# A change to a kernel

A Trainium2 kernel in Tile for eight cores. Each change is traced through the code before it is run; then its result is given, and at the end why.

## The inputs

From the reference program:

~~~python
D_MODEL = 1024
BATCH = 1
SEQ = 512
DEPTH = 1
ATT_GROUPS = ((128, 1), (512, 4), (2048, 16))
N_ATT_GROUPS = 3
ATT_HEADS_PER_GROUP = 4
ATT_HEAD_DIM = 128
N_ATT_HEADS = N_ATT_GROUPS * ATT_HEADS_PER_GROUP
ATT_GROUP_WIDTH = ATT_HEADS_PER_GROUP * ATT_HEAD_DIM
ATT_BLOCK = 128
ML_HEADS = 8
ML_QK_DIM = 64
ML_V_DIM = 128
ML_QK_WIDTH = ML_HEADS * ML_QK_DIM
ML_V_WIDTH = ML_HEADS * ML_V_DIM
ML_CHUNK = 64
CONV_WIDTH = 4
D_FF = 4 * D_MODEL
N_BUCKETS = 32
MAX_DISTANCE = 2048
N_BRANCHES = 2
EPS = 1e-6
IN_SPLITS = (
    N_ATT_GROUPS * ATT_GROUP_WIDTH,
    N_ATT_GROUPS * ATT_GROUP_WIDTH,
    N_ATT_GROUPS * ATT_GROUP_WIDTH,
    ML_QK_WIDTH,
    ML_QK_WIDTH,
    ML_V_WIDTH,
    ML_V_WIDTH,
    ML_HEADS,
    ML_HEADS,
    N_BRANCHES * D_MODEL,
)
D_IN = sum(IN_SPLITS)
kernel_name = 'hybrid_dilated_attn_mlstm_block'
_drawn_inputs = setup_float32
def setup_float32(seed: int = 0) -> dict:
    key = jax.random.key(0)
    ks = jax.random.split(key, 20)
    f32 = jnp.float32
    def w(k, shape, fan_in, gain=1.0):
        return jax.random.normal(k, shape, f32) * (gain * fan_in ** -0.5)
    def gain_vec(k, shape):
        return 1.0 + 0.02 * jax.random.normal(k, shape, f32)
    gate_bias_offset = jnp.stack([jnp.zeros((ML_HEADS,), f32),
                                  jnp.linspace(3.0, 6.0, ML_HEADS, dtype=f32)])
    return {
        'x': jax.random.normal(ks[0], (BATCH, SEQ, D_MODEL), f32),
        'c': jax.random.normal(ks[1], (BATCH, D_MODEL), f32),
        'w_ada': w(ks[2], (DEPTH, D_MODEL, 6 * D_MODEL), D_MODEL, 0.5),
        'b_ada': 0.02 * jax.random.normal(ks[3], (DEPTH, 6 * D_MODEL), f32),
        'norm1_g': gain_vec(ks[4], (DEPTH, D_MODEL)),
        'norm2_g': gain_vec(ks[5], (DEPTH, D_MODEL)),
        'w_in': w(ks[6], (DEPTH, D_MODEL, D_IN), D_MODEL),
        'b_if': gate_bias_offset + 0.1 * jax.random.normal(ks[7], (DEPTH, 2, ML_HEADS), f32),
        'conv_w': w(ks[8], (DEPTH, CONV_WIDTH, 2 * ML_QK_WIDTH), CONV_WIDTH),
        'conv_b': 0.02 * jax.random.normal(ks[9], (DEPTH, 2 * ML_QK_WIDTH), f32),
        'q_norm_g': gain_vec(ks[10], (DEPTH, ATT_HEAD_DIM)),
        'k_norm_g': gain_vec(ks[11], (DEPTH, ATT_HEAD_DIM)),
        'rel_bias': 0.5 * jax.random.normal(ks[12], (N_BUCKETS, N_ATT_HEADS), f32),
        'mlstm_norm_g': gain_vec(ks[13], (DEPTH, ML_V_WIDTH)),
        'w_att_out': w(ks[14], (DEPTH, ATT_GROUP_WIDTH, D_MODEL), ATT_GROUP_WIDTH),
        'w_ml_out': w(ks[15], (DEPTH, ML_V_WIDTH, D_MODEL), ML_V_WIDTH),
        'w_out': w(ks[16], (DEPTH, D_MODEL, D_MODEL), D_MODEL),
        'w_ff1': w(ks[17], (DEPTH, D_MODEL, D_FF), D_MODEL),
        'w_ff2': w(ks[18], (DEPTH, D_FF, D_MODEL), D_FF),
    }
def setup_float32(seed=0):
    import zlib
    import numpy as np
    out = dict(_drawn_inputs(seed))
    spreads = {}
    factors = {'norm1_g': 8.0,
     'norm2_g': 6.129,
     'conv_b': 64.0,
     'q_norm_g': 8.0,
     'k_norm_g': 8.0,
     'rel_bias': 4.803,
     'mlstm_norm_g': 38.786}
    for name, (base, spread) in spreads.items():
        noise = np.random.default_rng([zlib.crc32(name.encode()), seed]).standard_normal(out[name].shape)
        drawn = base * np.exp(spread * noise) if base else spread * noise
        out[name] = __import__('jax').numpy.asarray(drawn.astype(out[name].dtype))
    for name, factor in factors.items():
        out[name] = (out[name] * factor).astype(out[name].dtype)
    return out
def setup_inputs():
    return {k: jnp.asarray(v).astype(jnp.bfloat16) for k, v in setup_float32(0).items()}
~~~

## The kernel

This version passes the check below.

~~~python
import math
import numpy as np
import ml_dtypes
from concourse import mybir
import concourse.bass as bass
BF = mybir.dt.bfloat16
F32 = mybir.dt.float32
AF = mybir.ActivationFunctionType
OP = mybir.AluOpType
AX = mybir.AxisListType
GROUPS = [list(range(8))]
ALL = ("core_a", "core_b", "hbm")
NEG = -1.0e30
EPS = 1e-6
LAG = 4
O_AQ, O_AK, O_AV, O_MQ, O_MK, O_MV, O_MO, O_MI, O_G = 0, 1536, 3072, 4608, 5120, 5632, 6656, 7680, 7696
def input_shard_spec():
    return {
        "x": (None, ALL, None),
        "c": (None, ALL),
        "w_ada": (None, ALL, None),
        "w_att_out": (None, None, ALL),
        "w_ml_out": (None, None, ALL),
        "w_out": (None, None, ALL),
        "w_ff1": (None, None, ALL),
        "w_ff2": (None, ALL, None),
    }
def _bucket(dist):
    d = np.maximum(dist, 16).astype(np.float32)
    large = 16 + (np.log(d / np.float32(16)) / np.float32(math.log(2048 / 16)) * np.float32(16)).astype(np.int32)
    large = np.minimum(large, 31)
    return np.where(dist < 16, dist, large)
def _onehot():
    oh = np.zeros((33, 1536), np.float32)
    def put(f, delta, dil, ok):
        if ok:
            oh[int(_bucket(np.array(delta * dil))), f] = 1.0
        else:
            oh[32, f] = NEG
    for f in range(1024):
        d = 512 - f
        put(f, d, 1, 0 <= d <= 128)
    for f in range(256):
        d = 128 - f
        put(1024 + f, d, 4, 0 <= d <= 127)
        put(1280 + f, d // 4, 16, 0 <= d <= 127 and d % 4 == 0)
    return oh.astype(ml_dtypes.bfloat16)
def kernel(tc, ins, outs):
    nc = tc.nc
    out = outs[0]
    V, A, P, T, SP = nc.vector, nc.scalar, nc.gpsimd, nc.tensor, nc.sync
    pid = nc.partition_id()
    hh = pid // 2
    pp = pid % 2
    oh_d = nc.inline_tensor(_onehot(), name="oh_const")
    wrow_d = nc.dram_tensor("wrow_scratch", [1536], BF)
    w_in = ins["w_in"][0].rearrange("(k p) c -> p k c", p=128)
    with tc.sbuf_pool(name="dst", bufs=1) as db, \
            tc.sbuf_pool(name="sb", bufs=1) as sb, \
            tc.psum_pool(name="ps", bufs=7) as pp_ps, \
            tc.sbuf_pool(name="rot", bufs=2) as rot:
        def ps(shape, dt=F32, name="ps"):
            return pp_ps.tile(shape, dt, name=name, tag="ps")
        def ps1(shape, name):
            return pp_ps.tile(shape, F32, name=name, tag="px", bufs=1)
        def f32t(name):
            return rot.tile([128, 512], F32, name=name, tag="f32t", bufs=8)
        g1 = db.tile([128, 8, 16], F32, name="g1")
        ug = [db.tile([128, 4, 8, 64], BF, name=f"ug{i}") for i in range(2)]
        xT = db.tile([128, 8, 64], BF, name="xT")
        g2 = db.tile([128, 8, 32], F32, name="g2")
        h_all = [db.tile([128, 8, 256], BF, name=f"h_all{i}") for i in range(2)]
        att_all = [db.tile([128, 8, 128], BF, name=f"att_all{i}") for i in range(2)]
        ym_all = [db.tile([128, 8, 128], BF, name=f"ym_all{i}") for i in range(4)]
        xs_all = [db.tile([128, 8, 128], BF, name=f"xs_all{i}") for i in range(4)]
        ss_all = [db.tile([128, 512], BF, name=f"ss_all{i}") for i in range(2)]
        fr = [db.tile([128, 8, 128], BF, name=f"fr{j}") for j in range(3)]
        og = [db.tile([128, 8, 128], BF, name=f"og{j}") for j in range(3)]
        PIECES = ((0, 64), (64, 96), (96, 128))
        fl = [db.tile([128, 8, hi - lo], BF, name=f"fl{h}") for h, (lo, hi) in enumerate(PIECES)]
        ol = db.tile([128, 8, 128], BF, name="ol")
        dsts = [g1] + ug + [xT, g2] + h_all + att_all + ym_all + xs_all + ss_all + fr + og + fl + [ol]
        cc_cm = tc.collective(replica_groups=GROUPS, shared_outs=[d[:] for d in dsts], sems=len(dsts) + 1)
        cc = cc_cm.__enter__()
        sem_of = {id(d): cc.sems[i] for i, d in enumerate(dsts)}
        def gather(dst, src, pat="R p f -> S p R f"):
            cc.remote_dma_broadcast_einops(dst[:], src, remote_sem=sem_of[id(dst)], repeat=pat, sizes={"b": 8} if pat == SPREAD else None)
            cc.wait_inc(sem_of[id(dst)], 16, acquire=[dst[:]])
        def gather_cols(dst, src, sem, lo, hi):
            cc.remote_dma_broadcast_einops(dst[:, :, lo:hi], src, remote_sem=sem, repeat="R p f -> S p R f")
            cc.wait_inc(sem, 16, acquire=[dst[:, :, lo:hi]])
        SPREAD = "R (q b) f -> S (R q) b f"
        def alltoall(dst, src):
            cc.remote_dma_broadcast_einops(dst[:], src, remote_sem=sem_of[id(dst)], rearrange="R p S f -> S p R f")
            cc.wait_inc(sem_of[id(dst)], 16, acquire=[dst[:]])
        def sigmoid(dst, src):
            V.tensor_scalar(dst, src, -40.0, None, OP.max)
            A.activation(dst, dst, AF.Exp, scale=-1.0)
            A.activation(dst, dst, AF.Ln, bias=1.0)
            A.activation(dst, dst, AF.Exp, scale=-1.0)
        def warm(n):
            pwm = ps1([128, 512], "pwm")
            for _ in range(n):
                T.matmul(pwm[:], lhsT=ones_b[:, 0:128], rhs=ones_b[:], start=True, stop=True)
        ET = mybir.EngineType
        front = tc.manual_schedule(engines={ET.PE, ET.DVE, ET.Activation, ET.Pool, ET.SP})
        front.__enter__()
        ccol = sb.tile([128, 1], BF, name="ccol")
        A.dma_start(out=ccol[:], in_=ins["c"].rearrange("a p -> p a"))
        A.preload_act_table_set("natural_log_exp_and_others")
        xsh = sb.tile([64, 1024], BF, name="xsh")
        SP.dma_start(out=xsh[:], in_=ins["x"][0])
        wada1 = sb.tile([128, 2048], BF, name="wada1", tag="W4")
        wd = SP.dma_start(out=wada1[:], in_=ins["w_ada"][0, :, 0:2048])
        rows = sb.tile([64, 128], BF, name="rows")
        A.dma_start(out=rows[0:8, :], in_=ins["norm1_g"][0].rearrange("(k p) -> k p", p=128))
        A.dma_start(out=rows[16:64, :], in_=ins["b_ada"][0].rearrange("(k p) -> k p", p=128))
        A.dma_start(out=rows[8:16, :], in_=ins["norm2_g"][0].rearrange("(k p) -> k p", p=128))
        chain = [wd]
        def wload(dst, src, after=None):
            i = SP.dma_start(out=dst, in_=src)
            d = after if after is not None else (chain[-LAG] if len(chain) >= LAG else None)
            if d is not None:
                tc.add_manual_dep(i.ins, d.ins.name, mybir.DependencyInfo(mybir.DependencyClass.Sync, mybir.DependencyReason.DATA), reason="pace")
            chain.append(i)
            return i
        wqk = sb.tile([128, 8, 128], BF, name="wqk")
        wload(wqk[:, :, 0:64], w_in[:, :, bass.ds(pid * 64 + O_MQ, 64)])
        wload(wqk[:, :, 64:128], w_in[:, :, bass.ds(pid * 64 + O_MK, 64)])
        relt = sb.tile([32, 12], BF, name="relt")
        SP.dma_start(out=relt[:], in_=ins["rel_bias"][:, :])
        oh = sb.tile([33, 1536], BF, name="oh", tag="O3")
        SP.dma_start(out=oh[:], in_=oh_d[:, :])
        wmm = sb.tile([128, 8, 144], BF, name="wmm")
        SP.dma_start(out=wmm[:, 0:4, 0:128], in_=w_in[:, 0:4, bass.ds(pid * 128 + O_MV, 128)])
        rowb = sb.tile([128, 128], BF, name="rowb")
        V.memset(rowb[:], 0.0)
        bown = sb.tile([128, 2], BF, name="bown")
        V.memset(bown[:], 0.0)
        bif = sb.tile([1, 16], BF, name="bif")
        SP.dma_start(out=rowb[0:1, :], in_=ins["q_norm_g"][:, :])
        SP.dma_start(out=rowb[1:2, :], in_=ins["k_norm_g"][:, :])
        SP.dma_start(out=rowb[2:3, :], in_=ins["mlstm_norm_g"][:, bass.ds(pid * 128, 128)])
        SP.dma_start(out=rowb[3:7, :].rearrange("r (h c) -> r h c", h=2),
                    in_=ins["conv_w"][0].rearrange("r (h c) -> r h c", h=2)[:, :, bass.ds(pid * 64, 64)])
        SP.dma_start(out=rowb[7:8, :].rearrange("r (h c) -> r h c", h=2),
                    in_=ins["conv_b"].rearrange("r (h c) -> r h c", h=2)[:, :, bass.ds(pid * 64, 64)])
        SP.dma_start(out=bif[:], in_=ins["b_if"].rearrange("a b c -> a (b c)"))
        zer = sb.tile([128, 4], F32, name="zer")
        V.memset(zer[:], 0.0)
        ones_b = sb.tile([128, 512], BF, name="ones_b")
        V.memset(ones_b[:], 1.0)
        eps = sb.tile([128, 1], F32, name="eps")
        V.memset(eps[:], EPS)
        ones_f = sb.tile([128, 128], F32, name="ones_f")
        V.memset(ones_f[:], 1.0)
        own1 = sb.tile([128, 1], F32, name="own1")
        V.tensor_copy(own1[:], ones_f[:, bass.ds(pid, 1)])
        tri = sb.tile([128, 128], BF, name="tri")
        V.memset(tri[:], 0.0)
        idb = sb.tile([128, 128], BF, name="idb")
        P.affine_select(idb[:], ones_b[:, 0:128], pattern=[[1, 128]], compare_op=OP.is_equal, fill=0.0, base=0, channel_multiplier=-1)
        idr = sb.tile([128, 128], BF, name="idr")
        P.affine_select(idr[:], ones_b[:, 0:128], pattern=[[1, 128]], compare_op=OP.is_equal, fill=0.0, base=-127, channel_multiplier=1)
        idf = sb.tile([128, 128], F32, name="idf")
        P.affine_select(idf[:], ones_f[:], pattern=[[1, 128]], compare_op=OP.is_equal, fill=0.0, base=0, channel_multiplier=-1)
        warm(6)
        ss = sb.tile([64, 2], F32, name="ss")
        sq = sb.tile([64, 1024], BF, name="sq")
        A.activation(sq[:, 0:512], xsh[:, 0:512], AF.Square, accum_out=ss[:, 0:1])
        V.tensor_tensor_reduce(sq[:, 512:1024], xsh[:, 512:1024], xsh[:, 512:1024], 1.0, 0.0, OP.mult, OP.add, ss[:, 1:2])
        cf = sb.tile([128, 2], F32, name="cf")
        P.tensor_copy(cf[:, 0:1], ccol[:])
        P.tensor_scalar(cf[:, 1:2], cf[:, 0:1], -40.0, None, OP.max)
        P.affine_select(tri[:], tri[:], pattern=[[1, 128]], compare_op=OP.is_ge, fill=-1.0, base=0, channel_multiplier=-1)
        zrow = sb.tile([1, 512], F32, name="zrow")
        P.memset(zrow[:], 0.0)
        cFp = sb.tile([128, 4, 33], F32, name="cFp")
        P.memset(cFp[:], 0.0)
        sel = sb.tile([97, 128], BF, name="sel")
        P.memset(sel[:], 0.0)
        for q in range(4):
            P.memset(sel[32 * q:32 * q + 1, :], 1.0)
        selM = sb.tile([97, 128], BF, name="selM")
        P.memset(selM[:], 0.0)
        for q in range(2):
            P.memset(selM[32 * q:32 * q + 1, :], 1.0)
        relx = sb.tile([33, 3, 1], BF, name="relx")
        P.memset(relx[32:33, :, :], 1.0)
        rs1 = sb.tile([64, 1], F32, name="rs1")
        V.tensor_tensor(rs1[:], ss[:, 0:1], ss[:, 1:2], OP.add)
        A.activation(cf[:, 1:2], cf[:, 1:2], AF.Exp, scale=-1.0)
        A.activation(rs1[:], rs1[:], AF.Ln, scale=1.0 / 1024, bias=eps[0:64, :])
        A.activation(cf[:, 1:2], cf[:, 1:2], AF.Ln, bias=1.0)
        A.activation(rs1[:], rs1[:], AF.Exp, scale=-0.5)
        A.activation(cf[:, 1:2], cf[:, 1:2], AF.Exp, scale=-1.0)
        xn = sb.tile([64, 1024], BF, name="xn")
        V.tensor_scalar(xn[:, 0:512], xsh[:, 0:512], rs1[:], None, OP.mult)
        sc = sb.tile([128, 1], BF, name="sc")
        V.tensor_tensor(sc[:], cf[:, 0:1], cf[:, 1:2], OP.mult)
        V.tensor_scalar(xn[:, 512:1024], xsh[:, 512:1024], rs1[:], None, OP.mult)
        warm(2)
        us = sb.tile([128, 8, 64], BF, name="us")
        pts = []
        def own_tr(h):
            pt = ps([128, 4, 64], BF, "pt")
            for k in range(4):
                T.transpose(pt[:, k, :], xn[:, 512 * h + 128 * k:512 * h + 128 * k + 128], idb[0:64, 0:64])
            pts.append(pt)
        pa = ps([128, 16], F32, "pa")
        for b in range(16):
            T.matmul(pa[:, b:b + 1], lhsT=wada1[:, 128 * b:128 * b + 128], rhs=sc[:], start=True, stop=True)
        own_tr(0)
        own_tr(1)
        a1l = sb.tile([128, 16], F32, name="a1l")
        a1i = V.tensor_copy(a1l[:], pa[:])
        V.tensor_copy(us[:, 0:4, :], pts[0][:])
        gather(g1, a1l[:])
        gather(ug[0], us[:, 0:4, :], "R p k f -> S p k R f")
        ui = A.activation(us[:, 4:8, :], pts[1][:], AF.Copy)
        gather(ug[1], us[:, 4:8, :], "R p k f -> S p k R f")
        lneps = sb.tile([128, 1], F32, name="lneps")
        V.memset(lneps[:], math.log(EPS))
        tiny = sb.tile([128, 1], F32, name="tiny")
        V.memset(tiny[:], 1e-18)
        mean_b = sb.tile([128, 128], BF, name="mean_b")
        V.memset(mean_b[:], 1.0 / 128)
        MF = sb.tile([97, 512], BF, name="MF")
        P.memset(MF[:], 0.0)
        bigm = sb.tile([128, 4, 128], BF, name="bigm")
        P.memset(bigm[:], -NEG)
        P.affine_select(bigm[:], bigm[:], pattern=[[0, 4], [-1, 128]], compare_op=OP.is_gt, fill=0.0, base=0, channel_multiplier=1)
        mqT = sb.tile([128, 512], BF, name="mqT")
        mkT = sb.tile([128, 512], BF, name="mkT")
        P.memset(mqT[64:128, :], 0.0)
        P.memset(mkT[64:128, :], 0.0)
        for t in ss_all:
            P.memset(t[:], 0.0)
        pv = ps([128, 64], BF, "pv")
        T.transpose(pv[:], rows[:], idb[0:64, 0:64])
        vec = sb.tile([128, 64], F32, name="vec")
        V.tensor_copy(vec[:], pv[:])
        pxT = ps([128, 8, 64], BF, "pxT")
        for k in range(8):
            T.transpose(pxT[:, k, :], xsh[:, 128 * k:128 * k + 128], idb[0:64, 0:64])
        warm(8)
        xr = sb.tile([128, 8, 64], BF, name="xr")
        A.activation(xr[:], pxT[:], AF.Copy)
        ada = sb.tile([128, 6, 8], F32, name="ada")
        def ada_finish(lo, hi, src):
            v = ada[:, lo:hi, :].rearrange("p v k -> p (v k)")
            V.tensor_reduce(v, src[:].rearrange("p r f -> p f r"), AX.X, OP.add)
            V.tensor_tensor(v, v, vec[:, 16 + 8 * lo:16 + 8 * hi], OP.add)
        ada_finish(0, 2, g1)
        a1 = sb.tile([128, 8], F32, name="a1")
        V.scalar_tensor_tensor(a1[:], ada[:, 1, :], 1.0, vec[:, 0:8], OP.add, OP.mult)
        for g in range(3):
            V.tensor_copy(relx[0:32, g, :], relt[:, bass.ds(hh + 4 * g, 1)])
        wrow = sb.tile([1, 1536], BF, name="wrow", tag="R3")
        pws = []
        for n, (g, lo, hi) in enumerate(((0, 0, 512), (0, 512, 1024), (1, 1024, 1280), (2, 1280, 1536))):
            pw = ps([1, 512], F32, "pw")
            T.matmul(pw[:, 0:hi - lo], lhsT=relx[:, g, :], rhs=oh[:, lo:hi], start=True, stop=True)
            pws.append((pw, lo, hi))
        for k in range(8):
            v = ug[k // 4][:, k % 4, :, :]
            if k not in (1, 7):
                V.tensor_scalar(v, v, a1[:, k:k + 1], ada[:, 0, k:k + 1], OP.mult, OP.add)
            else:
                A.activation(v, v, AF.Identity, scale=a1[:, k:k + 1], bias=ada[:, 0, k:k + 1])
        wload(wmm[:, :, 128:144], w_in[:, :, O_MI:O_MI + 16], ui)
        wload(wmm[:, 4:8, 0:128], w_in[:, 4:8, bass.ds(pid * 128 + O_MV, 128)], ui)
        wak = [sb.tile([128, 8, 128], BF, name=f"wak{g}") for g in range(3)]
        waq = [sb.tile([128, 8, 128], BF, name=f"waq{g}") for g in range(3)]
        wv0 = sb.tile([128, 8, 128], BF, name="wv0")
        def wk_load(g, after=None):
            wload(wak[g][:], w_in[:, :, bass.ds(hh * 128 + O_AK + 512 * g, 128)], after)
        def wq_load(g, after=None):
            wload(waq[g][:], w_in[:, :, bass.ds(hh * 128 + O_AQ + 512 * g, 128)], after)
        wk_load(0)
        wq_load(0)
        def ut(k, lo=0, hi=8):
            return ug[k // 4][:, k % 4, lo:hi, :].rearrange("p r f -> p (r f)")
        uo = sb.tile([128, 8, 2, 128], BF, name="uo")
        for k in range(8):
            P.tensor_copy(uo[:, k, :, :], ut(k).rearrange("p (i r) -> p r i", r=4)[:, bass.ds(pp * 2, 2), :])
        for n in (1, 2, 3):
            pw, lo, hi = pws[n]
            last_a = A.activation(wrow[:, lo:hi], pw[:, 0:hi - lo], AF.Copy)
        for i in range(2):
            V.tensor_copy(bown[0:1, i:i + 1], bif[:, bass.ds(pid + 8 * i, 1)])
        last_v = V.tensor_copy(wrow[:, 0:512], pws[0][0][:])
        SP.dma_start(out=wrow_d.ap().rearrange("(p f) -> p f", p=1), in_=wrow[:])
        wload(wv0[:], w_in[:, :, bass.ds(hh * 128 + O_AV, 128)])
        alltoall(xT, xr[:])
        warm(1)
        front.__exit__(None, None, None)
        behind = [tc.issue_after(last_v.ins), tc.issue_after(last_a.ins)]
        for b in behind:
            b.__enter__()
        ms = tc.manual_schedule(engines={ET.PE, ET.SP, ET.DVE, ET.Activation})
        ms.__enter__()
        wk_load(1)
        wq_load(1)
        wk_load(2)
        wq_load(2)
        Tb = sb.tile([128, 513], BF, name="Tb")
        SP.dma_start(out=Tb[:], in_=bass.AP(tensor=wrow_d, offset=3 - pp * 2, ap=[[4, 128], [1, 513]]))
        Tb1 = sb.tile([128, 256], BF, name="Tb1")
        for g in (1, 2):
            src = bass.AP(tensor=wrow_d, offset=1024 + 256 * (g - 1) + 1, ap=[[1, 128], [1, 128]])
            SP.dma_start(out=Tb1[:, 128 * (g - 1):128 * g], in_=src)
        wmo = sb.tile([128, 8, 128], BF, name="wmo")
        wload(wmo[:], w_in[:, :, bass.ds(pid * 128 + O_MO, 128)])
        wav = sb.tile([128, 8, 256], BF, name="wav")
        for g in range(2):
            wload(wav[:, :, 128 * g:128 * g + 128], w_in[:, :, bass.ds(hh * 128 + O_AV + 512 * (g + 1), 128)])
        wg = [sb.tile([128, 8, 128], BF, name=f"wg{i}") for i in range(2)]
        for i in range(2):
            wload(wg[i][:], w_in[:, :, bass.ds(pid * 128 + O_G + 1024 * i, 128)])
        wada2 = sb.tile([128, 4096], BF, name="wada2", tag="C8")
        wload(wada2[:], ins["w_ada"][0, :, 2048:6144])
        wmlo = sb.tile([128, 8, 128], BF, name="wmlo")
        wload(wmlo[:], ins["w_ml_out"][0].rearrange("(p k) c -> p k c", p=128))
        wao = sb.tile([128, 4, 128], BF, name="wao")
        wload(wao[:], ins["w_att_out"][0].rearrange("(k p) c -> p k c", p=128))
        wo = sb.tile([128, 8, 128], BF, name="wo")
        wload(wo[:], ins["w_out"][0].rearrange("(p k) c -> p k c", p=128))
        wf1 = sb.tile([128, 8, 512], BF, name="wf1")
        wf2 = sb.tile([128, 4, 1024], BF, name="wf2")
        def wf1_load(lo, hi, after=None):
            wload(wf1[:, lo:hi, :], ins["w_ff1"][0].rearrange("(k p) c -> p k c", p=128)[:, lo:hi, :], after)
        wf1_load(0, 2)
        wf1_load(2, 4)
        def wf2_load(q, after=None):
            wload(wf2[:, q:q + 1, :], ins["w_ff2"][0].rearrange("(k p) c -> p k c", p=128)[:, q:q + 1, :], after)
        pq = ps([128, 512], F32, "pq")
        for k in range(8):
            T.matmul(pq[:], lhsT=wqk[:, k, :], rhs=ut(k), start=(k == 0), stop=(k == 7))
        mv = sb.tile([128, 4, 128], BF, name="mv")
        gl = sb.tile([128, 2, 4], F32, name="gl")
        for j in range(4):
            if j == 2:
                pvb = ps([128, 128], BF, "pvb")
                T.transpose(pvb[:], rowb[:], idb[:])
                vecb = sb.tile([128, 8], F32, name="vecb")
                V.tensor_copy(vecb[:], pvb[:, 0:8])
                bifb = sb.tile([128, 2], F32, name="bifb")
                pb = ps([128, 2], F32, "pb")
                T.matmul(pb[:], lhsT=ones_b[:, 0:128], rhs=bown[:], start=True, stop=True)
                V.tensor_copy(bifb[:], pb[:])
                qg = sb.tile([128, 1], F32, name="qg")
                V.tensor_scalar(qg[:], vecb[:, 0:1], 128 ** -0.5, None, OP.mult)
                cv = f32t("cv")
                A.activation(cv[:], pq[:], AF.Identity, scale=vecb[:, 6:7], bias=vecb[:, 7:8])
            pj = ps([128, 144], F32, "pj")
            for k in range(8):
                T.matmul(pj[:], lhsT=ut(k, 2 * j, 2 * j + 2), rhs=wmm[:, k, :], start=(k == 0), stop=(k == 7))
            V.tensor_copy(gl[:, :, j:j + 1], pj[:, 128:144].rearrange("p (a b) -> p a b", b=8)[:, :, bass.ds(pid, 1)])
            A.activation(mv[:, j, :], pj[:, 0:128], AF.Copy)
        li = sb.tile([128, 4], F32, name="li")
        V.tensor_scalar(li[:], gl[:, 0, :], bifb[:, 0:1], None, OP.add)
        zf = sb.tile([128, 4], F32, name="zf")
        V.tensor_scalar(zf[:], gl[:, 1, :], bifb[:, 1:2], None, OP.add)
        az = sb.tile([128, 4], F32, name="az")
        A.activation(az[:], zf[:], AF.Abs)
        A.activation(az[:], az[:], AF.Exp, scale=-1.0)
        A.activation(az[:], az[:], AF.Ln, bias=1.0)
        def conv(d):
            V.scalar_tensor_tensor(cv[:, d:512], pq[:, 0:512 - d], vecb[:, 6 - d:7 - d], cv[:, d:512], OP.mult, OP.add)
        conv(1)
        pre = sb.tile([128, 2, 4], F32, name="pre")
        V.scalar_tensor_tensor(pre[:, 0, :], zf[:], 0.0, az[:], OP.min, OP.subtract)
        V.tensor_tensor_scan(pre[:, 1, :], pre[:, 0, :], zer[:], 0.0, OP.add, OP.add)
        preb = sb.tile([128, 2, 2, 4], BF, name="preb")
        V.tensor_copy(preb[:, 0], pre[:])
        V.tensor_tensor(preb[:, 1], pre[:], preb[:, 0], OP.subtract)
        conv(2)
        conv(3)
        def uown(k):
            return uo[:, k, :, :].rearrange("p r i -> p (r i)")
        kg = vecb[:, 1:2]
        kh, qh = [None] * 3, [None] * 3
        def proj(w, pt, n, lo=0, hi=8):
            for k in range(lo, hi):
                T.matmul(pt, lhsT=w[:, k, :], rhs=ut(k) if n == 512 else uown(k), start=(k == 0), stop=(k == 7))
            return pt
        def square(s2, pt):
            A.activation(s2, pt, AF.Square)
        def rnorm(s2, n, pr=None):
            pr = ps([128, 512], F32, "pr") if pr is None else pr
            T.matmul(pr[:, 0:n], lhsT=mean_b[:], rhs=s2[:, 0:n], start=True, stop=True)
            r = f32t("rn")
            A.activation(r[:, 0:n], pr[:, 0:n], AF.Ln, bias=eps[:])
            A.activation(r[:, 0:n], r[:, 0:n], AF.Exp, scale=-0.5)
            return r
        def kfin(g, pt, r):
            n = 512 if g == 0 else 256
            kh[g] = sb.tile([128, n], BF, name=f"kh{g}")
            V.scalar_tensor_tensor(kh[g][:], pt, kg, r, OP.mult, OP.mult)
        def qfin(g, pt, r):
            qh[g] = sb.tile([128, 256], BF, name=f"qh{g}")
            v = [t.rearrange("p (r i) -> p r i", r=2) for t in (qh[g][:], pt, r)]
            V.scalar_tensor_tensor(v[0][:, :, ::-1], v[1], qg[:], v[2], OP.mult, OP.mult)
        def s2t():
            return rot.tile([128, 512], BF, name="s2")
        s2a = s2t()
        b0 = ps([128, 512], F32, "pk")
        b1 = ps([128, 512], F32, "pk")
        pk0 = proj(wak[0], b0[:], 512)
        square(s2a[:], pk0)
        s2b = s2t()
        pq0 = proj(waq[0], b1[:, 0:256], 256)
        square(s2b[:, 0:256], pq0)
        pF = ps([128, 4], F32, "pF")
        for i in range(2):
            T.matmul(pF[:], lhsT=tri[:], rhs=preb[:, i, 0, :], start=(i == 0), stop=False)
            T.matmul(pF[:], lhsT=ones_b[:, 0:128], rhs=preb[:, i, 1, :], start=False, stop=(i == 1))
        V.tensor_copy(cFp[:, :, 32:33], pF[:].rearrange("p (j a) -> p j a", a=1))
        V.tensor_tensor(cFp[:, :, 0:1], li[:].rearrange("p (j a) -> p j a", a=1), cFp[:, :, 32:33], OP.subtract)
        ev = f32t("ev")
        V.tensor_scalar(ev[:], cv[:], -40.0, None, OP.max)
        rk0 = rnorm(s2a, 512)
        v0 = sb.tile([128, 4, 128], BF, name="v0")
        pv0 = ps([128, 4, 128], F32, "pv0")
        rowp = ps([33, 512], F32, "rowp")
        for j in range(4):
            for k in range(8):
                T.matmul(pv0[:, j, :], lhsT=ut(k, 2 * j, 2 * j + 2), rhs=wv0[:, k, :], start=(k == 0), stop=(k == 7))
            if j == 0:
                for i in range(4):
                    T.transpose(rowp[:, 128 * i:128 * i + 128], cFp[:, i, :], idf[:])
        A.activation(ev[:], ev[:], AF.Exp, scale=-1.0)
        A.activation(ev[:], ev[:], AF.Ln, bias=1.0)
        Mr = sb.tile([1, 512], F32, name="Mr")
        V.tensor_tensor_scan(Mr[:], rowp[0:1, :], zrow[:], 0.0, OP.max, OP.max)
        A.activation(MF[0:1, :], Mr[:], AF.Copy)
        A.activation(MF[64:65, :], rowp[32:33, :], AF.Copy)
        kfin(0, pk0, rk0[:])
        V.tensor_tensor(MF[32:33, :], Mr[:], MF[0:1, :], OP.subtract)
        A.activation(ev[:], ev[:], AF.Exp, scale=-1.0)
        V.tensor_tensor(MF[96:97, :], rowp[32:33, :], MF[64:65, :], OP.subtract)
        P.tensor_tensor(mqT[0:64, :], cv[0:64, :], ev[0:64, :], OP.mult)
        V.tensor_copy(v0[:], pv0[:])
        V.tensor_tensor(mkT[0:64, :], cv[64:128, :], ev[64:128, :], OP.mult)
        pk1 = proj(wak[1], b1[:, 256:512], 256)
        square(s2b[:, 256:512], pk1)
        b2 = ps([128, 512], F32, "pk")
        pq1 = proj(waq[1], b2[:, 0:256], 256, 0, 3)
        pM = ps([128, 512], F32, "pM")
        T.matmul(pM[:], lhsT=selM[0:65, :], rhs=MF[0:65, :], start=True, stop=True)
        pMd = ps([128, 512], F32, "pMd")
        T.matmul(pMd[:], lhsT=selM[0:65, :], rhs=MF[0:65, :], start=True, stop=False)
        T.matmul(pMd[:], lhsT=idb[:], rhs=bigm[:].rearrange("p a b -> p (a b)"), start=False, stop=True)
        Dm = sb.tile([128, 4, 512], F32, name="Dm", tag="D8")
        def decay(j):
            A.activation(Dm[:, j, 128 * j:128 * j + 128], pMd[:, 128 * j:128 * j + 128], AF.Exp, scale=-1.0, bias=cFp[:, j, 0:1])
            if j < 3:
                A.activation(Dm[:, j, 128 * j + 128:512], pM[:, 128 * j + 128:512], AF.Exp, scale=-1.0, bias=cFp[:, j, 0:1])
        decay(0)
        r1 = rnorm(s2b, 512)
        s2c = s2t()
        proj(waq[1], pq1, 256, 3, 8)
        pm = ps1([128, 512], "pm")
        T.matmul(pm[:], lhsT=sel[:], rhs=MF[:], start=True, stop=True)
        em = f32t("em")
        V.tensor_scalar(em[:], pm[:], -40.0, None, OP.max)
        qfin(0, pq0, r1[:, 0:256])
        kfin(1, pk1, r1[:, 256:512])
        for j in range(1, 4):
            decay(j)
        pk2 = proj(wak[2], b2[:, 256:512], 256)
        square(s2c[:], b2[:])
        wT = sb.tile([128, 4, 512], BF, name="wT", tag="W4")
        def ml_mm(pS, j, o):
            T.matmul(pS[:, o:o + 512 - 128 * j], lhsT=mkT[:, 128 * j:128 * j + 128], rhs=mqT[:, 128 * j:512], start=True, stop=True)
        def ml_w(pS, j, o):
            V.scalar_tensor_tensor(wT[:, j, 128 * j:512], pS[:, o:o + 512 - 128 * j], 0.125, Dm[:, j, 128 * j:512], OP.mult, OP.mult)
        attT = sb.tile([128, 2, 128], BF, name="attT")
        pe2 = sb.tile([128, 2, 768], BF, name="pe2", tag="O3")
        peT2 = sb.tile([128, 2, 6, 128], BF, name="peT2", tag="R3")
        scores, dgs = [], []
        def att_s0(rr, p0):
            mx = sb.tile([128, 3], F32, name=f"mx{rr}")
            s = sb.tile([128, 768], F32, name=f"s{rr}")
            V.tensor_tensor_reduce(s[:, 0:512], p0[:], Tb[:, 1 - rr:513 - rr], 1.0, NEG, OP.add, OP.max, mx[:, 0:1])
            return s, mx
        def att_scores(rr, s0mx):
            s, mx = s0mx
            V.tensor_tensor_reduce(s[:, 512:768], p1s[:, rr, :], Tb1[:], 1.0, NEG, OP.add, OP.max, mx[:, 1:2])
            V.tensor_scalar(mx[:, 2:3], mx[:, 0:1], mx[:, 1:2], -1.0, OP.max, OP.mult)
            ls = sb.tile([128, 2], F32, name=f"ls{rr}")
            scores.append((s, mx, ls))
        def att_exp(rr):
            s, mx, ls = scores[rr]
            A.activation(pe2[:, rr, :], s[:], AF.Exp, bias=mx[:, 2:3], accum_out=ls[:, 0:1])
        def att_norm(rr):
            ls = scores[rr][2]
            V.reciprocal(ls[:, 1:2], ls[:, 0:1])
        def att_diag(rr):
            ls = scores[rr][2]
            dg = sb.tile([128, 128], BF, name=f"dg{rr}")
            V.tensor_scalar(dg[:], idr[:], ls[:, 1:2], None, OP.mult)
            dgs.append(dg)
        def att_tr(rr):
            dg = dgs[rr]
            pe = pe2[:, rr, :]
            peT = peT2[:, rr, :, :]
            pt0 = ps([128, 512], F32, "pt0")
            for t in range(4):
                T.matmul(pt0[:, 128 * t:128 * t + 128], lhsT=pe[:, 128 * t:128 * t + 128], rhs=dg[:], start=True, stop=True)
            V.tensor_copy(peT[:, 0:4, :].rearrange("p a b -> p (a b)"), pt0[:])
            pt1 = ps([128, 256], F32, "pt1")
            for t in range(2):
                T.matmul(pt1[:, 128 * t:128 * t + 128], lhsT=pe[:, 512 + 128 * t:640 + 128 * t], rhs=dg[:], start=True, stop=True)
            A.activation(peT[:, 4:6, :].rearrange("p a b -> p (a b)"), pt1[:], AF.Copy)
        def att_pv(rr, copy):
            po = ps([128, 128], F32, "po")
            for t in (4, 5, 0, 1, 2, 3):
                lv = v0[:, t, :] if t < 4 else v12[:, rr, 128 * (t - 4):128 * (t - 4) + 128]
                T.matmul(po[:], lhsT=lv, rhs=peT2[:, rr, t, :], start=(t == 4), stop=(t == 3))
            copy(attT[:, rr, :], po[:])
        def s1_mm(rr):
            sl = slice(128 * rr, 128 * rr + 128)
            for g in (1, 2):
                T.matmul(p1s[:, rr, 128 * (g - 1):128 * g], lhsT=qh[g][:, sl], rhs=kh[g][:, sl], start=True, stop=True)
        def s0_mm(rr):
            T.matmul(p0[rr][:], lhsT=qh[0][:, 128 * rr:128 * rr + 128], rhs=kh[0][:], start=True, stop=True)
        s2d = s2t()
        b3 = ps([128, 512], F32, "pk")
        pSa = ps([128, 512], F32, "pS")
        pSb = ps([128, 512], F32, "pS")
        b4 = ps([128, 512], F32, "pr")
        pmo = ps([128, 512], F32, "pmo")
        p0 = [ps([128, 512], F32, "s0") for _ in range(2)]
        p1s = ps([128, 2, 256], F32, "s1")
        pd = ps([128, 512], F32, "pd")
        def pmo_mm(lo, hi):
            for k in range(lo, hi):
                T.matmul(pmo[:], lhsT=wmo[:, k, :], rhs=ut(k), start=(k == 0), stop=(k == 7))
        pq2 = proj(waq[2], b3[:, 0:256], 256)
        square(s2d[:, 0:256], pq2)
        ml_mm(pSa, 0, 0)
        ml_mm(pSb, 1, 128)
        ml_mm(pSb, 3, 0)
        ml_w(pSa, 0, 0)
        pSc = ps1([128, 256], "pSc")
        ml_mm(pSc, 2, 0)
        pmo_mm(0, 1)
        T.matmul(b4[:], lhsT=mean_b[:], rhs=s2c[:], start=True, stop=True)
        T.matmul(b3[:, 256:512], lhsT=mean_b[:], rhs=s2d[:, 0:256], start=True, stop=True)
        r2, r3 = f32t("rn"), f32t("rn")
        A.activation(r2[:], b4[:], AF.Ln, bias=eps[:])
        A.activation(r3[:, 0:256], b3[:, 256:512], AF.Ln, bias=eps[:])
        A.activation(r2[:], r2[:], AF.Exp, scale=-0.5)
        A.activation(r3[:, 0:256], r3[:, 0:256], AF.Exp, scale=-0.5)
        ml_w(pSb, 1, 128)
        ml_w(pSb, 3, 0)
        ml_w(pSc, 2, 0)
        pmo_mm(1, 4)
        s0_mm(0)
        qfin(1, pq1, r2[:, 0:256])
        kfin(2, pk2, r2[:, 256:512])
        qfin(2, pq2, r3[:, 0:256])
        s0a = att_s0(0, p0[0])
        A.activation(em[:], em[:], AF.Exp, scale=-2.0, bias=lneps[:])
        pn = ps1([128, 512], "pn")
        for j in range(4):
            T.matmul(pn[:, 128 * j:512], lhsT=mv[:, j, :], rhs=wT[:, j, 128 * j:512], start=(j == 0), stop=(j == 3))
        for j in range(4):
            T.matmul(pd[:, 128 * j:512], lhsT=ones_b[:, 0:128], rhs=wT[:, j, 128 * j:512], start=(j == 0), stop=(j == 3))
        n2 = sb.tile([128, 512], BF, name="n2")
        A.activation(n2[:], pn[:], AF.Square)
        den = f32t("den")
        A.activation(den[:], pd[:], AF.Square, scale=math.sqrt(EPS))
        pmo_mm(4, 6)
        s1_mm(0)
        s1_mm(1)
        s0_mm(1)
        att_scores(0, s0a)
        att_exp(0)
        s0b = att_s0(1, p0[1])
        att_scores(1, s0b)
        att_exp(1)
        pmo_mm(6, 8)
        pms = ps([128, 512], F32, "pms")
        T.matmul(pms[:], lhsT=mean_b[:], rhs=n2[:], start=True, stop=True)
        emo = f32t("emo")
        v12 = sb.tile([128, 2, 256], BF, name="v12")
        def att_v(rr):
            pv2 = ps([128, 256], F32, "pv2")
            for k in range(8):
                T.matmul(pv2[:], lhsT=uo[:, k, rr, :], rhs=wav[:, k, :], start=(k == 0), stop=(k == 7))
            return pv2
        att_norm(0)
        V.tensor_scalar(emo[:], pmo[:], -40.0, None, OP.max)
        att_diag(0)
        V.tensor_tensor(den[:], den[:], em[:], OP.max)
        pv2a = att_v(0)
        A.activation(v12[:, 0, :], pv2a[:], AF.Copy)
        A.activation(emo[:], emo[:], AF.Exp, scale=-1.0)
        pv2b = att_v(1)
        A.activation(v12[:, 1, :], pv2b[:], AF.Copy)
        att_norm(1)
        V.scalar_tensor_tensor(den[:], den[:], 1e18, pms[:], OP.min, OP.add)
        att_diag(1)
        A.activation(den[:], den[:], AF.Ln, bias=tiny[:])
        att_tr(0)
        A.activation(emo[:], emo[:], AF.Ln, bias=1.0)
        pa2 = ps([128, 32], F32, "pa2")
        for b in range(32):
            T.matmul(pa2[:, b:b + 1], lhsT=wada2[:, 128 * b:128 * b + 128], rhs=sc[:], start=True, stop=True)
        a2l = sb.tile([128, 32], F32, name="a2l")
        V.tensor_copy(a2l[:], pa2[:])
        gather(g2, a2l[:])
        eg_att = sb.tile([128, 512], F32, name="eg_att")
        eg_ml = sb.tile([128, 512], F32, name="eg_ml")
        def gate_mm(i, pg, lo, hi):
            for k in range(lo, hi):
                T.matmul(pg[:], lhsT=wg[i][:, k, :], rhs=ut(k), start=(k == 0), stop=(k == 7))
        pg0 = ps([128, 512], F32, "pg")
        gate_mm(0, pg0, 0, 1)
        att_tr(1)
        gate_mm(0, pg0, 1, 2)
        att_pv(0, lambda o, i: A.activation(o, i, AF.Copy))
        gather(att_all[0], attT[:, 0, :])
        gate_mm(0, pg0, 2, 3)
        V.scalar_tensor_tensor(emo[:], den[:], 0.5, emo[:], OP.mult, OP.add)
        A.activation(emo[:], emo[:], AF.Exp, scale=-1.0)
        att_pv(1, V.tensor_copy)
        gather(att_all[1], attT[:, 1, :])
        HALF = (slice(0, 256), slice(256, 512))
        hT = sb.tile([128, 512], BF, name="hT")
        for h, hs in enumerate(HALF):
            hi_ = V.scalar_tensor_tensor(hT[:, hs], pn[:, hs], vecb[:, 2:3], emo[:, hs], OP.mult, OP.mult)
            gather(h_all[h], hT[:, hs], SPREAD)
        for lo, hi in ((4, 6), (6, 8)):
            wf1_load(lo, hi, hi_)
        def sig2(dst, src, first=HALF):
            groups = (HALF,) if first is HALF else (first, HALF[1:])
            for hs in [hs for g in groups for hs in g]:
                V.tensor_scalar(dst[:, hs], src[:, hs], -40.0, None, OP.max)
            for g in groups:
                for kw in (dict(func=AF.Exp, scale=-1.0), dict(func=AF.Ln, bias=1.0), dict(func=AF.Exp, scale=-1.0)):
                    for hs in g:
                        A.activation(dst[:, hs], dst[:, hs], **kw)
        gate_mm(0, pg0, 3, 8)
        sig2(eg_att, pg0)
        sh2 = sb.tile([128, 8], BF, name="sh2")
        ada_finish(2, 6, g2)
        V.tensor_copy(sh2[:], ada[:, 3, :])
        xTf = xT[:].rearrange("p r f -> p (r f)")
        a2f = sb.tile([128, 8], F32, name="a2f")
        V.scalar_tensor_tensor(a2f[:], ada[:, 4, :], 1.0, vec[:, 8:16], OP.add, OP.mult)
        own = sb.tile([128, 4], F32, name="own")
        V.tensor_copy(own[:, 0:1], ada[:, 2, bass.ds(pid, 1)])
        V.tensor_copy(own[:, 3:4], ada[:, 5, bass.ds(pid, 1)])
        V.tensor_copy(own[:, 2:3], a2f[:, bass.ds(pid, 1)])
        V.tensor_tensor(own[:, 1:2], own[:, 0:1], own[:, 2:3], OP.mult)
        late = sb.tile([128, 16, 128], F32, name="late", tag="D8")
        pg1 = ps([128, 512], F32, "pg")
        gate_mm(1, pg1, 0, 8)
        sig2(eg_ml, pg1, (slice(0, 128), slice(128, 256)))
        g2d = late[:, 1, :]
        V.tensor_scalar(g2d, idf[:], own[:, 3:4], None, OP.mult)
        xTa = sb.tile([128, 512], F32, name="xTa", tag="wqk")
        A.activation(xTa[:], xTf, AF.Copy, scale=own[:, 2:3])
        t2 = f32t("t2")
        def tsl(j):
            return slice(128 * j, 128 * j + 128)
        p2 = ps([128, 512], F32, "pya")
        p2v = p2[:].rearrange("p (q r i) -> p r q i", q=2, r=2)
        for rr in range(2):
            for k in range(4):
                T.matmul(p2v[:, rr], lhsT=wao[:, k, :], rhs=att_all[rr][:, 2 * k:2 * k + 2, :], start=(k == 0), stop=(k == 3))
        t1 = f32t("t1")
        def t1_mul(j):
            V.tensor_tensor(t1[:, tsl(j)].rearrange("p (i r) -> p r i", r=4), p2[:].rearrange("p (r i) -> p r i", r=4)[:, :, 32 * j:32 * j + 32],
                            eg_att[:, tsl(j)].rearrange("p (i r) -> p r i", r=4), OP.mult)
        t1_mul(0)
        t1_mul(1)
        for j in range(4):
            p1 = ps([128, 128], F32, "py")
            for k in range(8):
                T.matmul(p1[:], lhsT=wmlo[:, k, :], rhs=h_all[j // 2][:, k, tsl(j % 2)], start=(k == 0), stop=(k == 7))
            V.tensor_tensor(t2[:, tsl(j)], p1[:], eg_ml[:, tsl(j)], OP.mult)
            ym = sb.tile([128, 128], BF, name=f"ym{j}")
            V.tensor_tensor(ym[:], t1[:, tsl(j)], t2[:, tsl(j)], OP.add)
            if 1 <= j < 3:
                t1_mul(j + 1)
            gather(ym_all[j], ym[:], SPREAD)
        pg2 = ps([128, 128], F32, "pg2")
        T.matmul(pg2[:], lhsT=ones_f[:], rhs=g2d, start=True, stop=True)
        g2o = late[:, 0, :]
        V.tensor_copy(g2o, pg2[:])
        pT = ps([128, 4], F32, "pT")
        def shift_mm(f):
            for k in range(8):
                T.matmul(pT[:, f:f + 1], lhsT=wf1[:, k, 128 * f:128 * f + 128], rhs=sh2[:, k:k + 1], start=(k == 0), stop=(k == 7))
        shift_mm(0)
        shift_mm(1)
        x2 = sb.tile([128, 512], F32, name="x2", tag="waq0")
        x2t = sb.tile([128, 4, 128], F32, name="x2t", tag="wak2")
        x2q = sb.tile([128, 512], BF, name="x2q")
        ssl = sb.tile([1, 2, 2, 256], BF, name="ssl", tag="wak1")
        def outproj(j):
            pw2 = ps([128, 128], F32, "pw2")
            for k in range(8):
                T.matmul(pw2[:], lhsT=wo[:, k, :], rhs=ym_all[j][:, k, :], start=(k == 0), stop=(k == 7))
            xs = sb.tile([128, 128], BF, name=f"xs{j}")
            xi = V.scalar_tensor_tensor(xs[:], pw2[:], own[:, 1:2], xTa[:, tsl(j)], OP.mult, OP.add)
            gather(xs_all[j], xs[:])
            V.scalar_tensor_tensor(x2[:, tsl(j)], pw2[:], own[:, 0:1], xTf[:, tsl(j)], OP.mult, OP.add)
            if j < 3:
                x2_sq(j)
            return xi
        def x2_sq(j):
            A.activation(x2q[:, tsl(j)], x2[:, tsl(j)], AF.Square)
        pss = ps1([128, 512], "pss")
        def sumsq(j):
            T.matmul(pss[:, tsl(j)], lhsT=ones_b[:, 0:128], rhs=x2q[:, tsl(j)], start=True, stop=True)
        rb = sb.tile([128, 512], BF, name="rb")
        hd = sb.tile([128, 4, 4, 128], BF, name="hd", tag="W4")
        fo = sb.tile([128, 4, 1024], BF, name="fo", tag="C8")
        def pf_new():
            return [ps([128, 2, 128], F32, "pf") for _ in range(2)]
        def ff1_main(j, pf, lo, hi):
            for f in range(lo, hi):
                for k in range(8):
                    T.matmul(pf[f // 2][:, f % 2, :], lhsT=wf1[:, k, tsl(f)], rhs=xs_all[j][:, k, :], start=(k == 0), stop=(k == 7))
        def ff1(j):
            pf = pf_new()
            ff1_main(j, pf, 0, 4)
            return pf
        def ff1_act(j, pf, mid=[]):
            rl = []
            for h in range(2):
                if h == 1:
                    for o in mid[:1]:
                        o()
                r = rot.tile([128, 2, 128], F32, name="rl")
                V.tensor_tensor(r[:], pf[h][:], rb[:, tsl(j)].rearrange("p (a t) -> p a t", a=1).broadcast_to([128, 2, 128]), OP.mult)
                A.activation(r[:, 0, :], r[:, 0, :], AF.Relu, bias=shT[:, 2 * h:2 * h + 1])
                A.activation(hd[:, j, 2 * h, :], r[:, 0, :], AF.Square)
                rl.append(r[:, 1, :])
            ops = [lambda h=h: V.tensor_scalar(rl[h], rl[h], shT[:, 2 * h + 1:2 * h + 2], 0.0, OP.add, OP.max) for h in range(2)]
            ops += [lambda h=h: V.tensor_tensor(hd[:, j, 2 * h + 1, :], rl[h], rl[h], OP.mult) for h in range(2)]
            for o in mid[1:2] + ops[:1] + mid[2:3] + ops[1:2] + mid[3:] + ops[2:]:
                o()
        def ff2(j):
            pf2 = [ps([128, 512], F32, "pf2") for _ in range(2)]
            cs = [slice(512 * c, 512 * c + 512) for c in range(2)]
            order = [(c, f) for c in range(2) for f in range(4)]
            if j == 0:
                order = [(c, f) for fs in ((0, 1, 2), (3,)) for c in range(2) for f in fs]
            for c, f in order:
                T.matmul(pf2[c][:], lhsT=hd[:, j, f, :], rhs=wf2[:, f, cs[c]], start=(f == 0), stop=(f == 3))
            for c in range(2):
                if c == 1 and j < 1:
                    V.tensor_copy(fo[:, j, cs[c]], pf2[c][:])
                else:
                    A.activation(fo[:, j, cs[c]], pf2[c][:], AF.Copy)
            alltoall(fr[j], fo[:, j, :].rearrange("p (s c) -> p s c", s=8))
        def ff2_last(h):
            lo, hi = PIECES[h]
            w = hi - lo
            pf2 = ps([128, 8, w], F32, "pf2")
            for f in (0, 2, 1, 3):
                T.matmul(pf2[:], lhsT=hd[:, 3, f, :], rhs=wf2[:, f, :].rearrange("p (s c) -> p s c", s=8)[:, :, lo:hi],
                         start=(f == 0), stop=(f == 3))
            fh = fo[:, 3, 8 * lo:8 * hi].rearrange("p (s c) -> p s c", s=8)
            if h == 1:
                A.activation(fh, pf2[:], AF.Copy)
            else:
                V.tensor_copy(fh, pf2[:])
            alltoall(fl[h], fh)
        def final_last(h):
            lo, hi = 64 * h, 64 * h + 64
            pz = ps([128, 64], F32, "pz")
            for p in ((0,), (1, 2))[h]:
                for r in range(8):
                    T.matmul(pz[:, PIECES[p][0] - lo:PIECES[p][1] - lo], lhsT=idb[:], rhs=fl[p][:, r, :], start=(r == 0), stop=(r == 7))
            ob = sb.tile([128, 64], BF, name=f"obl{h}")
            zg = late[:, 7, lo:hi]
            return (lambda: V.tensor_tensor(zg, pz[:], g2o[:, lo:hi], OP.mult),
                    lambda: V.tensor_tensor(ob[:], zg, x2t[:, 3, lo:hi], OP.add),
                    lambda: gather_cols(ol, ob[:], cc.sems[len(dsts) - 1 + h], lo, hi))
        def final_steps(j):
            ob = sb.tile([128, 128], BF, name=f"ob{j}")
            zg = late[:, 4 + j, :]
            if j < 2:
                pz = late[:, 2 + j, :]
            else:
                pzt = ps([128, 128], F32, "pz")
                pz = pzt[:]
                for r in range(8):
                    T.matmul(pz, lhsT=idb[:], rhs=fr[j][:, r, :], start=(r == 0), stop=(r == 7))
            gated = [lambda: V.tensor_tensor(zg, pz, g2o, OP.mult),
                     lambda: V.tensor_tensor(ob[:], zg, x2t[:, j, :], OP.add)]
            if j == 0:
                z4 = late[:, 8:12, :]
                P.tensor_tensor(z4, fr[j][:, 0:4, :], fr[j][:, 4:8, :], OP.add)
                P.tensor_tensor(z4[:, 0:2, :], z4[:, 0:2, :], z4[:, 2:4, :], OP.add)
                gated = [lambda: V.tensor_tensor(pz, z4[:, 0, :], z4[:, 1, :], OP.add)] + gated
            elif j == 1:
                z2 = late[:, 12:13, :]
                P.tensor_tensor(z2, fr[j][:, 0:1, :], fr[j][:, 1:2, :], OP.add)
                P.tensor_tensor(z2, z2, fr[j][:, 2:3, :], OP.add)
                gated = [lambda: V.tensor_reduce(pz, fr[j][:, 3:8, :].rearrange("p r c -> p c r"), AX.X, OP.add),
                         lambda: V.tensor_tensor(pz, pz, z2[:, 0, :], OP.add)] + gated
            return gated, ob
        def final(j):
            steps, ob = final_steps(j)
            for o in steps:
                o()
            return ob
        def final_send(j, ob):
            gather(og[j], ob[:])
            return SP.dma_start(out=out[0, 128 * j:128 * j + 128, :], in_=og[j][:].rearrange("p r f -> p (r f)"))
        def ss_send(h):
            hs = slice(256 * h, 256 * h + 256)
            A.activation(ssl[:, h, 0, :], pss[0:1, hs], AF.Copy)
            i = V.tensor_tensor(ssl[:, h, 1, :], pss[0:1, hs], ssl[:, h, 0, :], OP.subtract)
            d = ss_all[h]
            cc.remote_dma_broadcast_einops(d[0:8, :], ssl[:, h].rearrange("p a f -> p (a f)"), remote_sem=sem_of[id(d)], repeat="R p f -> S (R p) f")
            cc.wait_inc(sem_of[id(d)], 16, acquire=[d[:]])
            return i
        def norm(h):
            pst = ps([128, 256], F32, "pst")
            for n in range(2):
                T.matmul(pst[:], lhsT=ones_b[:, 0:128], rhs=ss_all[h][:, 256 * n:256 * n + 256], start=(n == 0), stop=(n == 1))
            rs2 = f32t("rs2")
            A.activation(rs2[:, 0:256], pst[:], AF.Ln, scale=1.0 / 1024, bias=eps[:])
            A.activation(rb[:, 256 * h:256 * h + 256], rs2[:, 0:256], AF.Exp, scale=-0.5)
        ms.__exit__(None, None, None)
        ms = tc.manual_schedule(engines={ET.PE, ET.SP, ET.DVE, ET.Activation, ET.Pool})
        ms.__enter__()
        outproj(0)
        shift_mm(2)
        outproj(1)
        shift_mm(3)
        shT = sb.tile([128, 4], F32, name="shT")
        A.activation(shT[:], pT[:], AF.Copy)
        outproj(2)
        sumsq(0)
        outproj(3)
        sumsq(1)
        si = ss_send(0)
        x2_sq(3)
        for q in range(2):
            wf2_load(q, si)
        pf0 = pf_new()
        ff1_main(0, pf0, 0, 3)
        sumsq(2)
        sumsq(3)
        si2 = ss_send(1)
        for q in range(2, 4):
            wf2_load(q, si2)
        ff1_main(0, pf0, 3, 4)
        norm(0)
        pf1 = pf_new()
        ff1_main(1, pf1, 0, 4)
        ff1_act(0, pf0)
        ff1_act(1, pf1)
        norm(1)
        def x2_tr(lo, hi):
            px2 = ps([128, 128 * (hi - lo)], F32, "px2")
            for j in range(lo, hi):
                i = T.transpose(px2[:, tsl(j - lo)], x2[:, tsl(j)], idf[:])
                first = i if j == lo else first
            A.activation(x2t[:, lo:hi, :].rearrange("p a b -> p (a b)"), px2[:], AF.Copy)
            return first
        x2_tr(0, 2)
        ff2(0)
        pf2_ = ff1(2)
        ff1_act(2, pf2_)
        ob0 = final(0)
        ff2(1)
        final_send(0, ob0)
        pf3 = ff1(3)
        steps, ob1 = final_steps(1)
        ff1_act(3, pf3, steps)
        gather(og[1], ob1[:])
        ff2(2)
        for h in range(3):
            ff2_last(h)
        xi_ = x2_tr(2, 4)
        st1 = SP.dma_start(out=out[0, 128:256, :], in_=og[1][:].rearrange("p r f -> p (r f)"))
        tc.add_manual_dep(st1.ins, xi_.ins.name, mybir.DependencyInfo(mybir.DependencyClass.Sync, mybir.DependencyReason.DATA), reason="pace")
        steps, ob2 = final_steps(2)
        l0, l1 = final_last(0), final_last(1)
        steps[0]()
        steps[1]()
        final_send(2, ob2)
        l0[0]()
        l1[0]()
        for l in (l0, l1):
            l[1]()
            l[2]()
        SP.dma_start(out=out[0, 384:512, :], in_=ol[:].rearrange("p r f -> p (r f)"))
        ms.__exit__(None, None, None)
        for b in reversed(behind):
            b.__exit__(None, None, None)
        cc_cm.__exit__(None, None, None)
~~~

## The check

Each version is built for the chip and then run in the instruction-level simulator with its race detector on. The run must end, and the outputs must be finite and agree with the reference within bounds. A version can fail by a data race, a semaphore race, a deadlock, NaN or inf, wrong values, a read of memory that it has not written, or a refusal by the build. The simulator fills memory that was never written with NaN and refuses most reads of bytes that still belong to an earlier tile. Tile gives a tile its slot at its first write; tiles of one tag take their slots in the order in which the code first writes them, while other ready work may be reordered; a deadlock over slots is found when the kernel is built.

## Change 1, to the kernel above

~~~diff
--- before.py
+++ after.py
@@ -227,9 +227,6 @@
         V.memset(mean_b[:], 1.0 / 128)
         MF = sb.tile([97, 512], BF, name="MF")
         P.memset(MF[:], 0.0)
-        bigm = sb.tile([128, 4, 128], BF, name="bigm")
-        P.memset(bigm[:], -NEG)
-        P.affine_select(bigm[:], bigm[:], pattern=[[0, 4], [-1, 128]], compare_op=OP.is_gt, fill=0.0, base=0, channel_multiplier=1)
         mqT = sb.tile([128, 512], BF, name="mqT")
         mkT = sb.tile([128, 512], BF, name="mkT")
         P.memset(mqT[64:128, :], 0.0)
@@ -449,12 +446,12 @@
         pq1 = proj(waq[1], b2[:, 0:256], 256, 0, 3)
         pM = ps([128, 512], F32, "pM")
         T.matmul(pM[:], lhsT=selM[0:65, :], rhs=MF[0:65, :], start=True, stop=True)
-        pMd = ps([128, 512], F32, "pMd")
-        T.matmul(pMd[:], lhsT=selM[0:65, :], rhs=MF[0:65, :], start=True, stop=False)
-        T.matmul(pMd[:], lhsT=idb[:], rhs=bigm[:].rearrange("p a b -> p (a b)"), start=False, stop=True)
         Dm = sb.tile([128, 4, 512], F32, name="Dm", tag="D8")
         def decay(j):
-            A.activation(Dm[:, j, 128 * j:128 * j + 128], pMd[:, 128 * j:128 * j + 128], AF.Exp, scale=-1.0, bias=cFp[:, j, 0:1])
+            d = Dm[:, j, 128 * j:128 * j + 128]
+            V.tensor_scalar(d, pM[:, 128 * j:128 * j + 128], cFp[:, j, 0:1], None, OP.max)
+            A.activation(d, d, AF.Exp, scale=-1.0, bias=cFp[:, j, 0:1])
+            P.affine_select(d, d, pattern=[[1, 128]], compare_op=OP.is_ge, fill=0.0, base=0, channel_multiplier=-1)
             if j < 3:
                 A.activation(Dm[:, j, 128 * j + 128:512], pM[:, 128 * j + 128:512], AF.Exp, scale=-1.0, bias=cFp[:, j, 0:1])
         decay(0)
~~~

### Trace

1. The hunks, in diff order.
 - Hunk 1 removes `bigm` (SBUF, [128, 4, 128] BF, 1 KiB a partition), its Pool memset and its Pool select.
 - Hunk 2a removes `pMd`, one tile of PSUM tag "ps" (7 slots), and its two matmuls.
 - Hunk 2b rewrites the diagonal block of `decay(j)`: a DVE max from `pM` into `Dm`, an ACT Exp in place, a Pool select in place. The off-diagonal Exp stays. No semaphore is named by hand.

2. Is a removed name still read? Apart from its own Pool select, `bigm` was read only by the second `pMd` matmul, and `pMd` only by the first line of `decay`; all of these are gone. `idb` and `selM` keep other readers. No `wait_inc` belongs to the removed block.

3. Does the mask match? The old select kept 1e30 where p - t > 0, so the Exp gave 0 for p > t. The new one keeps `d` where t - p >= 0 and fills 0.0 elsewhere. At p=0 every t is kept; at p=64, t=63 is zeroed and t=64 kept; at p=127 only t=127 is kept. The masks are the same for every j, because both indices are local to the diagonal block.

4. Does the max alter kept values? `pM` is `selM` rows 0 and 32 (ones) times `MF` rows 0 and 32, the bf16 head and remainder of `Mr`; row 64 of `selM` is zero. `Mr` is the running max of li - F from 0, and `cFp[:, j, 0:1]` is li - F of source p. For p <= t, M_t >= a_p up to the remainder's rounding, so the max returns `pM` or corrects it by that rounding. The kept value is exp(a - M), as before.

5. Could masked entries overflow before being zeroed? For p > t, a_p can exceed M_t, but the max then gives d = a_p, exponent 0 and value 1. Every exponent is at most 0, so the Exp cannot make inf. The clamp closes that.

6. Are the operands legal? DVE reads one PSUM tensor, `pM`, F32, with a [128, 1] F32 SBUF scalar; the Trainium skill (PSUM page) bars two PSUM tensor inputs, and pointer scalars do not count. The output is F32 SBUF. Pool touches only `Dm` in SBUF, so the ban on Pool in PSUM is respected. `d` is [128, 128], which fits pattern `[[1, 128]]`.

7. Is the three-engine chain ordered? DVE writes `d`, ACT reads and writes it, Pool reads and writes it, then `ml_w` on DVE reads `Dm[:, j, 128 * j:512]`. All go through one tile, so Tile records each RAW and WAW and makes the semaphores. DVE and ACT both read `pM`'s bank, a collision if simultaneous; Tile serializes same-bank pairs of two engines.

8. Is all of `Dm` that is read also written? j=0: columns 0-127 by the chain, 128-511 by the second Exp. j=2: 256-383 and 384-511. j=3: 384-511 only, and `ml_w` starts at 384. `Dm` takes slot D8 at the DVE write; `late`, sharing the tag, is first written at `g2d`, after the `ml_w` reads in DVE order.

9. Can the PSUM slots deadlock? First writes now run b2, pM, pr, b3, pSa, pSb, pmo, b4, p0[0]. `pM` dies at `decay(3)`, before b3 in the code; `pr` dies in `rnorm`. When b4 is written, b2, b3, pSa, pSb and pmo may be live, six with b4. p0[0] makes seven even with pSa still held. `pd` then follows `ml_w`, `kfin(2)` and `qfin(2)`, which free pSa, pSb, b2 and b3. Would strict seven-back rotation make b4 wait on b2, whose last reader `kfin(2)` needs b4? Slots come from a free pool, so that pairing is not imposed.

10. Can the new Pool work jam an engine? `ms` does not fix Pool's order here. Each select needs only its Exp; the later `gather(g2, ...)` needs `a2l`, which follows PE work on `wT` and so follows these selects through `Dm`. Dependency order keeps the selects ahead of it. On DVE, `decay(0)` waits on the `pM` matmul, and on ACT the Exp waits on that DVE line; both producers stand earlier in the code. `decay(1)` to `decay(3)` are alike. No cycle forms, only added latency.

11. Nothing found ends in a fault. The riskiest new access is the Pool in-place select of `d` between ACT's Exp and `ml_w`'s read; tracked dependencies on the single tile `Dm` close it. Some doubt remains over slot timing and Pool placement. The forecast is a pass.

Verdict before the run: it passes the check (chance of passing: 90 in 100).

### Result

The version passed the check.

## Why change 1 passed

A near version produced NaN or inf:

~~~text
concourse.bass_interp.WorkerFailure: Worker process crashed during simulation: 1 (exit code 1), 2 (exit code 1), 3 (exit code 1), 4 (exit code 1), 5 (exit code 1), 6 (exit code 1), 7 (exit code 1), 8 (exit code 1)
Worker 1 raised bass_rust.NonfiniteError: dt.float32@pM_596_set:[[512, 128], [1, 512]]_acted has 3054 nonfinite elements, 4.6600341796875%
(The other workers' errors are in this exception's `raised`, and on stderr.)
~~~

From that version to this one:

~~~diff
--- before.py
+++ after.py
@@ -450,6 +450,9 @@
         def decay(j):
             d = Dm[:, j, 128 * j:128 * j + 128]
-            A.activation(Dm[:, j, 128 * j:512], pM[:, 128 * j:512], AF.Exp, scale=-1.0, bias=cFp[:, j, 0:1])
+            V.tensor_scalar(d, pM[:, 128 * j:128 * j + 128], cFp[:, j, 0:1], None, OP.max)
+            A.activation(d, d, AF.Exp, scale=-1.0, bias=cFp[:, j, 0:1])
             P.affine_select(d, d, pattern=[[1, 128]], compare_op=OP.is_ge, fill=0.0, base=0, channel_multiplier=-1)
+            if j < 3:
+                A.activation(Dm[:, j, 128 * j + 128:512], pM[:, 128 * j + 128:512], AF.Exp, scale=-1.0, bias=cFp[:, j, 0:1])
         decay(0)
         r1 = rnorm(s2b, 512)
~~~

The change could most easily have broken in the masked half of each diagonal block, where source p is later than t. There `cFp[:, j, 0:1]` holds a_p, which can far exceed the running maximum M_t in `pM`, so Exp of a_p - M_t can overflow before the mask is applied. The line that keeps it right is `V.tensor_scalar(d, pM[:, 128 * j:128 * j + 128], cFp[:, j, 0:1], None, OP.max)`: the exponent becomes a_p - max(M_t, a_p), at most 0, and equal to a_p - M_t up to rounding on kept entries.

The near version ran `A.activation(Dm[:, j, 128 * j:512], pM[:, 128 * j:512], AF.Exp, ...)` straight over that half. Its message reports 3054 nonfinite elements in the activated `pM`, on worker 1 at least, and all eight workers crashed. The `P.affine_select` with `fill=0.0` stands in both versions and comes too late: the nonfinite values exist as soon as Exp writes them. The lines that differ are the max and the split of the Exp.

Off the diagonal no clamp is needed, since every t from `128 * j + 128` on follows p, and `Mr` scans with `OP.max`, so M_t covers a_p up to the bf16 remainder's rounding. Kept diagonal values are unchanged up to the same rounding.

The trace in hindsight. The forecast was right. Step 5 decided it, with step 3 for the mask and step 4 for the kept values; the near version's overflow confirms the danger step 5 named.

Step 9's count, "b2, b3, pSa, pSb and pmo may be live, six with b4", holds: b1, whose second half is `pk1`, is last read in `kfin(1, pk1, ...)`, which stands before b3's first write in the code. Its list "b2, pM, pr, b3" is right in order.

Step 9's close, "Slots come from a free pool", rests on the builder's allocation; the build's success settles that no slot deadlock arises. Step 10's placement of Pool work is settled for the simulator likewise. A chip run: not run.

To carry over. When a mask added before an Exp is replaced by a select after it, check the exponent of the entries to be masked: they must be bounded before the Exp, because the later fill does not undo an overflow that the checker sees at the activation.
